# A change to a kernel

A Trainium2 kernel in Tile. Each change is traced through the code before it is run; then its result is given, and at the end why.

## The inputs

From the reference program:

~~~python
D_MODEL = 1024
BATCH = 1
SEQ = 256
DEPTH = 1
CTX_LEN = 256
GRID_W = 64
EPS = 1e-6
N_MOD = 6
GDN_HEADS = 8
GDN_HEAD_DIM = 128
GDN_WIDTH = GDN_HEADS * GDN_HEAD_DIM
GDN_CHUNK = 64
CONV_SIZE = 3
GLA_HEADS = 4
GLA_KEY_DIM = D_MODEL // 2
GLA_VALUE_DIM = D_MODEL
GLA_DK = GLA_KEY_DIM // GLA_HEADS
GLA_DV = GLA_VALUE_DIM // GLA_HEADS
GLA_GATE_RANK = 16
GLA_GATE_NORMALIZER = 16.0
GLA_CHUNK = 64
N_EXPERTS = 32
TOP_K = 4
D_EXPERT = D_MODEL
SWIGLU_LIMIT = 7.0
SWIGLU_ALPHA = 1.702
MOE_BLOCK = 128
IN_SPLITS = (GDN_WIDTH, GDN_WIDTH, GDN_WIDTH, GDN_WIDTH, 2 * GDN_HEADS, 2 * GDN_HEADS,
             GLA_KEY_DIM, GLA_KEY_DIM, GLA_VALUE_DIM, GLA_VALUE_DIM, 2 * GLA_GATE_RANK, 2 * D_MODEL)
D_IN = 4 * GDN_WIDTH + 4 * GDN_HEADS + 2 * GLA_KEY_DIM + 2 * GLA_VALUE_DIM + 2 * GLA_GATE_RANK + 2 * D_MODEL
F32 = jnp.float32
_first_inputs = first_inputs
_narrow_inputs = first_inputs
D_MIX = D_MODEL
N_HEADS_A = 8
HEAD_DIM_A = 64
Q_BLOCK = 128
N_HEADS_B = 8
def setup_inputs(seed=0):
    out = dict(first_inputs(seed))
    for name, value in second_inputs(seed + 1).items():
        if name != "x":
            out[name + "_2"] = value
    return out
def setup_inputs(seed=0):
    import zlib
    import numpy as np
    out = dict(_drawn_inputs(seed))
    spreads = {}
    factors = {'q_lat_norm_2': 4.714, 'conv_b_2': 6.953}
    for name, (base, spread) in spreads.items():
        noise = np.random.default_rng([zlib.crc32(name.encode()), seed]).standard_normal(out[name].shape)
        drawn = base * np.exp(spread * noise) if base else spread * noise
        out[name] = __import__('jax').numpy.asarray(drawn.astype(out[name].dtype))
    for name, factor in factors.items():
        out[name] = (out[name] * factor).astype(out[name].dtype)
    return out
~~~

## The kernel

This version passes the check below. Parts that the changes do not touch are left out, as marked.

~~~python
import itertools
from contextlib import ExitStack, nullcontext
import concourse.bass as bass
import concourse.tile as tile
from concourse import mybir
F32 = mybir.dt.float32
F32R = mybir.dt.float32r
I32 = mybir.dt.int32
U32 = mybir.dt.uint32
AF = mybir.ActivationFunctionType
OP = mybir.AluOpType
PSUM = bass.MemoryType.PSUM
DRAM = bass.MemoryType.DRAM
P = 128
# ... lines 15 to 20 left out
    K = Ctx()
    K.tc, K.nc, K.I, K.es = tc, tc.nc, I, es
    nc = K.nc
    K.const = es.enter_context(tc.tile_pool(name="const", reuse_waits="tile", bufs=1))
    K.dram = es.enter_context(tc.tile_pool(name="scratch", bufs=1, space=DRAM))
    c = K.const
    jp = c.tile([P, P], F32, name="jp")
    nc.gpsimd.iota(jp, pattern=[[1, P]], base=0, channel_multiplier=-1, allow_small_or_imprecise_dtypes=True)
    K.ident = c.tile([P, P], F32, name="ident")
    nc.vector.tensor_scalar(K.ident, jp, 0.0, None, op0=OP.is_equal)
    K.upT = c.tile([P, P], F32, name="upT")
    nc.vector.tensor_scalar(K.upT, jp, 0.0, None, op0=OP.is_ge)
    K.loT = c.tile([P, P], F32, name="loT")
    nc.vector.tensor_scalar(K.loT, jp, 0.0, None, op0=OP.is_le)
    K.ones = c.tile([P, P], F32, name="ones")
    nc.vector.memset(K.ones, 1.0)
    return K
def split(K, src, hi, lo, lo_eng=None):
    K.nc.scalar.activation(hi, src, AF.Copy)
    (lo_eng or K.nc.vector).tensor_sub(lo, src, hi)
# ... lines 41 to 54 left out
    for _ in range(3):
# ... lines 56 to 75 left out
def pre(K, dbg=None):
# ... lines 77 to 79 left out
    K.psum_es = ExitStack()
    psum = K.psum_es.enter_context(tc.tile_pool(name="psum", reuse_waits="tile", bufs=1, space=PSUM))
    K.psum = psum
# ... lines 83 to 94 left out
    K.nmg = vecs[:, 16:24]
    K.gateb = vecs[:, 24:32]
    K.outg = c.tile([P, 3], F32, name="outg")
# ... lines 98 to 106 left out
    K.wsp = es.enter_context(tc.tile_pool(name="wsp", reuse_waits="tile", bufs=1))
# ... lines 108 to 115 left out
    K.csP = csP
    K.modT = c.tile([P, 2, 2, 8], F32, name="modT")
    K.modD = K.dram.tile([2, 2048], F32, name="modD")
# ... lines 119 to 149 left out
    K.h_es = ExitStack()
# ... lines 151 to 153 left out
    K.hh, K.hl = hh, hl
# ... lines 155 to 170 left out
    K.sc1 = c.tile([P, 2, 8], F32, name="sc1")
# ... lines 172 to 181 left out
    K.ring = ring
    K.early = early
    K.early_es = pe
    K.pre_es = es
    K.G = G
    K.mod_steps = mod_steps
def bcast_rows(nc, eng, out, src, n, parts=P):
    eng.dma_start(out, dap(src, 0, [[0, parts], [1, n]]))
def gates(K, dbg=None):
    tc, nc, I, c, psum = K.tc, K.nc, K.I, K.pc, K.psum
    K.pads = []
    K.gdn_es = ExitStack()
# ... lines 194 to 200 left out
    K.npad = 0
    es = ExitStack()
    gp = es.enter_context(tc.tile_pool(name="gp", reuse_waits="tile", bufs=1, side="right"))
    K.taps = c.tile([P, 216], F32, name="taps")
# ... lines 205 to 220 left out
    K.gr = c.tile([64, 512], F32, name="gr")
# ... lines 222 to 227 left out
    K.beta = c.tile([P, 2, 4, 8], F32, name="beta")
# ... lines 229 to 263 left out
    pg = K.G()
    nc.tensor.matmul(pg[:, 0:32], K.upT, gs[:, 0], start=True, stop=False, skip_group_check=True)
    nc.tensor.matmul(pg[:, 32:64], K.loT, gs[:, 1], start=False, stop=True, skip_group_check=True)
    K.gc = c.tile([P, 64], F32, name="gc")
    nc.vector.tensor_copy(K.gc, pg[:, 0:64])
    K.ngc = c.tile([P, 64], F32, name="ngc")
# ... lines 270 to 274 left out
    K.gD = K.dram.tile([64, P], F32, name="gD")
    nc.sync.dma_start(K.gD, grow)
    sel = gp.tile([P, 2, P], F32, name="sel")
    nc.vector.tensor_copy(sel[:, 0, :], K.ident[:, 127:128].to_broadcast([P, P]))
    nc.vector.tensor_copy(sel[:, 1, :], K.ident[:, 0:1].to_broadcast([P, P]))
    pl = K.G()
    nc.tensor.matmul(pl[:, 0:32], sel[:, 0, :], K.gc[:, 0:32], start=True, stop=False, skip_group_check=True)
    nc.tensor.matmul(pl[:, 32:64], sel[:, 1, :], K.gc[:, 32:64], start=False, stop=True, skip_group_check=True)
    K.gl = c.tile([P, 64], F32, name="gl")
    nc.scalar.activation(K.gl, pl[:, 0:64], AF.Exp)
    K.kds = c.tile([P, 64], F32, name="kds")
    nc.vector.tensor_sub(K.kds, pl[:, 0:64], K.gc)
    nc.scalar.activation(K.kds, K.kds, AF.Exp)
    K.neg = c.tile([P, 64], F32, name="neg")
    nc.scalar.activation(K.neg, K.gc, AF.Exp)
    nc.vector.tensor_scalar(K.neg, K.neg, -1.0, None, op0=OP.mult)
    K.isd = c.tile([P, 2], F32, name="isd")
    for d in range(2):
        nc.vector.tensor_reduce(K.isd[:, d:d + 1],
                                K.ident.rearrange("p (h d x) -> p d h x", d=2, x=16)[:, d],
                                axis=mybir.AxisListType.XY, op=OP.add)
    es.close()
    K.gpool = K.gdn_es.enter_context(tc.tile_pool(name="gdn", reuse_waits="tile", bufs=1, side="right"))
    K.oaD = K.dram.tile([P, 8, 2, P], F32, name="oaD")
    K.aq = c.tile([P, 2, 8], F32, name="aq")
    K.ABt = K.gpool.tile([P, 2, 2, 2, 4, P], F32, name="AB")
    K.AB = [K.ABt[:, x] for x in range(2)]
    nc.gpsimd.memset(K.ABt, 0.0)
def conv_silu(K, src, n_tok, ct, out, eng):
    nc = K.nc
    pl, pc = K.pads[K.npad % 2]
# ... lines 306 to 323 left out
def wsplit(K, src, n, eng=None):
# ... lines 325 to 329 left out
def gdn_pair(K, pr):
# ... lines 331 to 343 left out
    for hh in range(2):
# ... lines 345 to 369 left out
        for t in range(2):
            nc.tensor.matmul(pn[:, t:t + 1], sq[:, t * P:(t + 1) * P], K.ones[:, 0:1], start=(t == 0), stop=(t == 1),
                             skip_group_check=True)
# ... lines 373 to 394 left out
    for hh, H in enumerate(heads):
        h = H.h
        pg = K.G()
# ... lines 398 to 428 left out
    X = gp.tile([P, 2, 512], F32, name="X", bufs=1)
# ... lines 430 to 446 left out
    nc.scalar.activation(X[:, 1].rearrange("p (b a) -> p b a", a=32), Y.rearrange("p a b -> p b a"), AF.Copy)
    for c in range(2):
        cs = slice(c * 64, c * 64 + 64)
        SQ.dma_start(solD[0, cs], X[cs, 0])
        SQ.dma_start(dap(solD, P * 512 + c * 512, [[1024, 64], [1, 512]]), X[cs, 1])
# ... lines 452 to 458 left out
    for hh, H in enumerate(heads):
        H.T = [K.AB[d][:, hh, d] for d in range(2)]
        H.U = [K.AB[1 - d][:, hh, d] for d in range(2)]
    yield
def gdn_levels(K, heads):
    nc, gp = K.nc, K.gpool
    mt, A = heads[0].mt2, K.AB
    def T(d, p, c, n):
        return A[d][p:p + n, :, d, :, c:c + n]
    def U(d, p, c, n):
        return A[1 - d][p:p + n, :, d, :, c:c + n]
    def bank():
        return K.psum.tile([P, 2, 4, 64], F32, name="sc", bufs=2)
    pairs = [(0, 0, 32), (0, 64, 96), (1, 32, 0), (1, 96, 64)]
    px = bank()
    for d, s, r in pairs:
        for h in range(2):
            for t in range(4):
                nc.tensor.matmul(px[r:r + 32, h, t, 0:32], mt[s:s + 32, h, d, t, r:r + 32], T(d, s, s, 32)[:, h, t],
                                 start=True, stop=True, skip_group_check=True)
# ... lines 479 to 482 left out
    for d, s, r in pairs:
        for h in range(2):
            for t in range(4):
                u = U(d, r, r, 32)[:, h, t]
                nc.tensor.matmul(pz[r:r + 32, h, t, 0:32], u, x[r:r + 32, h, t], start=True, stop=True, skip_group_check=True)
                nc.tensor.matmul(pw[s:s + 32, h, t, 0:32], x[r:r + 32, h, t], u, start=True, stop=True, skip_group_check=True)
    for d, s, r in pairs:
        nc.scalar.activation(A[d][r:r + 32, :, d, :, s:s + 32], pz[r:r + 32, :, :, 0:32], AF.Copy, scale=-1.0)
        nc.scalar.activation(A[1 - d][s:s + 32, :, d, :, r:r + 32], pw[s:s + 32, :, :, 0:32], AF.Copy, scale=-1.0)
    for d, s, r in ((0, 0, 64), (1, 64, 0)):
        px = bank()
        for h in range(2):
            for t in range(4):
                nc.tensor.matmul(px[r:r + 64, h, t], mt[s:s + 64, h, d, t, r:r + 64], T(d, s, s, 64)[:, h, t],
                                 start=True, stop=True, skip_group_check=True)
# ... lines 498 to 500 left out
        for h in range(2):
            for t in range(4):
                nc.tensor.matmul(pz[s:s + 64, h, t], x[r:r + 64, h, t], U(d, r, r, 64)[:, h, t],
                                 start=True, stop=True, skip_group_check=True)
        nc.scalar.activation(A[1 - d][s:s + 64, :, d, :, r:r + 64], pz[s:s + 64], AF.Copy, scale=-1.0)
def gdn_scan(K, heads):
# ... lines 507 to 511 left out
    S = [None] * 4
    for i in range(4):
# ... lines 514 to 517 left out
        else:
            pk = bank()
            for c, ((H, d), t) in enumerate(zip(chains, ts)):
                nc.tensor.matmul(pk[:, c, :], H.kT[:, t * P:(t + 1) * P], S[c], start=True, stop=True, skip_group_check=True)
            ws = []
            for c, ((H, d), t) in enumerate(zip(chains, ts)):
# ... lines 524 to 528 left out
        for c, ((H, d), t) in enumerate(zip(chains, ts)):
            nc.tensor.matmul(pv[:, c, :], H.U[d][:, t, :], ws[c], start=True, stop=True, skip_group_check=True)
        if i < 3:
            pS = bank()
            vks = []
            for c, ((H, d), t) in enumerate(zip(chains, ts)):
# ... lines 535 to 537 left out
        if i >= 2:
            vns = []
            for c, ((H, d), t) in enumerate(zip(chains, ts)):
# ... lines 541 to 543 left out
        if i < 3:
            for c, ((H, d), t) in enumerate(zip(chains, ts)):
                nc.tensor.matmul(pS[:, c, :], H.kt[:, t, :], vks[c], start=True, stop=True, skip_group_check=True)
        if i >= 2:
            for c, ((H, d), t) in enumerate(zip(chains, ts)):
                o = po[:, c // 2, t, :]
                nc.tensor.matmul(o, H.qg[:, d, t, :], S[c], start=(i == 2 and c == 0), stop=False, skip_group_check=True)
                nc.tensor.matmul(o, H.at[:, d, t, :], vns[c], start=False, stop=(i == 3 and c == 3), skip_group_check=True)
        if i < 3:
            for c in range(4):
                sn = gp.tile([P, P], F32, name="S", bufs=6)
                if i == 0:
                    nc.scalar.activation(sn, pS[:, c, :], AF.Copy)
                else:
                    nc.vector.scalar_tensor_tensor(sn, S[c], K.gl[:, cols[c]:cols[c] + 1], pS[:, c, :], op0=OP.mult, op1=OP.add)
                S[c] = sn
# ... lines 560 to 563 left out
def gdn(K, dbg=None):
    K.glaD = K.dram.tile([P, 4, 2816], F32, name="glaD")
    K.actD = K.dram.tile([P, 4, 2, 1024], F32, name="actD")
    K.mp = K.gpool
# ... lines 568 to 588 left out
def lat_act(K, i, cg):
    nc = K.nc
    th = K.wsp.tile([P, 2, 256], F32, name="la", bufs=2)
    st = K.wsp.tile([P, 2, 256], F32, name="la", bufs=2) if i < 2 else th
# ... lines 593 to 598 left out
def gla_proj(K, h, to=None):
    nc, psum = K.nc, K.psum
    D = K.glaD[:, h]
    def out(ps, n, c0):
# ... lines 603 to 607 left out
        t = K.wsp.tile([P, 512], F32, name="la", bufs=2)
# ... lines 609 to 617 left out
def gla_gates(K, b):
    nc, gp, I = K.nc, K.gpool, K.I
    if b == 0:
        K.wga = []
        for d, s in enumerate("fb"):
# ... lines 623 to 640 left out
    for i, l in enumerate(ls):
# ... lines 642 to 656 left out
def tok_proj(K, col, tiles, done):
# ... lines 658 to 664 left out
    pss = [K.psum.tile([P, 512], F32, name="pj", bufs=2) for _ in range(len(tiles) // 2)]
    for k4 in range(2):
        hi = K.wsp.tile([P, 4, 256], F32R, name="whi", bufs=2)
        lo = K.wsp.tile([P, 4, 256], F32R, name="wlo", bufs=2)
        split(K, ws[k4], hi, lo)
        for t in tiles:
            o = pss[t // 2][:, t % 2 * 256:t % 2 * 256 + 256]
            ts = slice(t * P, (t + 1) * P)
            for kk in range(4):
# ... lines 674 to 676 left out
                mm3(nc, o, K.hh[:, k, ts], K.hl[:, k, ts], hi[:, kk, :], lo[:, kk, :], first, last, skip_group_check=True)
    for t in tiles:
        done(t, pss[t // 2][:, t % 2 * 256:t % 2 * 256 + 256])
def gla(K, dbg=None):
# ... lines 681 to 688 left out
    K.ob = K.mo.tile([P, 2, 4, 256], F32, name="ob", tag="x1")
# ... lines 690 to 703 left out
    for h in range(4):
# ... lines 705 to 711 left out
        for d in range(2):
# ... lines 713 to 718 left out
            nc.vector.tensor_sub(x, g[:, 0:2], g[:, 0:2, :, ri:ri + 1].to_broadcast([P, 2, 2, 64]))
# ... lines 720 to 726 left out
            B = g[:, 0:2, bi[0], bi[1]:bi[1] + 1].to_broadcast([P, 2, 64])
# ... lines 728 to 737 left out
            nc.vector.tensor_sub(kd.rearrange("p t s i -> p t (s i)"), last.to_broadcast([P, 4, P]),
# ... lines 739 to 749 left out
            S = None
            for i in range(4):
                t = CH[d][i]
                if i >= 2:
                    pa = K.G()
                    for sb in range(2):
                        nc.tensor.matmul(pa[sb * 64:sb * 64 + 64, sb * 64:sb * 64 + 64], k1[:, t, sb, :], q1[:, t, sb, :],
                                         start=True, stop=True, skip_group_check=True)
                    nc.tensor.matmul(pa[s0 * 64:s0 * 64 + 64, s1 * 64:s1 * 64 + 64], xx[:, 1, t, :], xx[:, 0, t, :],
                                     start=False, stop=True, skip_group_check=True)
# ... lines 760 to 763 left out
                    nc.gpsimd.affine_select(out=a, in_=a, pattern=[[st, P]], compare_op=OP.is_ge, fill=0.0, base=0,
                                            channel_multiplier=-st)
                    o = po[:, t * 256:(t + 1) * 256]
                    nc.tensor.matmul(o, qg[:, t].rearrange("p s i -> p (s i)"), S, start=(d == 0 and i == 2), stop=False,
                                     skip_group_check=True)
                    nc.tensor.matmul(o, a, v[:, t, :], start=False, stop=(d == 1 and i == 3), skip_group_check=True)
                if i < 3:
                    pS = psum.tile([P, 512], F32, name="sc", bufs=2)
                    nc.tensor.matmul(pS[:, :256], kdt[:, i, :], v[:, t, :], start=True, stop=True)
                    sn = gp.tile([P, 256], F32, name="S", bufs=6)
                    if i == 0:
                        nc.scalar.activation(sn, pS[:, :256], AF.Copy)
                    else:
                        nc.vector.scalar_tensor_tensor(sn, S, gl[:, t:t + 1], pS[:, :256], op0=OP.mult, op1=OP.add)
                    S = sn
# ... lines 779 to 793 left out
def norm_a(K):
# ... lines 795 to 797 left out
    K.na = []
# ... lines 799 to 804 left out
    for t in range(2):
        for h4 in range(2):
            junk = K.wsp.tile([P, 512], F32, name="la", bufs=2)
# ... lines 808 to 816 left out
def merge(K, rc, dbg=None):
    tc, nc, I, psum, c = K.tc, K.nc, K.I, K.psum, K.const
    es = ExitStack()
    mp = es.enter_context(tc.tile_pool(name="merge", reuse_waits="tile", bufs=1, side="right"))
    K.mp = mp
    gt = mp.tile([P, 2, 1024], F32, name="gt")
    xl = mp.tile([P, 2, 1024], F32, name="xl")
    g1 = mp.tile([P, 1024], F32, name="g1")
    feats = [[mp.tile([P, 8, 256], F32R, name="yT0" + n) for n in "hl"]]
    y = mp.tile([P, 2, 1024], F32, name="y")
    feats.append([mp.tile([P, 8, 256], F32R, name="yT1" + n) for n in "hl"])
    K.wload = []
    wpools = iter(K.rings[:2] + [K.ring] * 3 + K.rings[2:7] + [K.ring] * 2)
    def out_proj(name, lhs_hi, lhs_lo, order, done):
        pss = {}
        for n, k4 in order:
            if n not in pss:
                pss[n] = [psum.tile([P, 512], F32, name=("pj", "sc")[n], bufs=2) for _ in range(2)]
            wpool = next(wpools)
            src = I[name][0, k4 * 512:(k4 + 1) * 512, n * 512:(n + 1) * 512].rearrange("(k p) n -> p k n", p=P)
            with tc.issue_after(K.wload[-1]) if K.wload else nullcontext():
                if wpool is K.ring:
                    ws = [wpool.tile([P, 2, 512], F32, name="w") for _ in range(2)]
# ... lines 840 to 847 left out
            for k2 in range(2):
                hi = K.wsp.tile([P, 2, 512], F32R, name="whi", bufs=2)
                lo = K.wsp.tile([P, 2, 512], F32R, name="wlo", bufs=2)
                split(K, ws[k2], hi, lo)
# ... lines 852 to 864 left out
    def to_feat(src, scale, yTh, yTl):
        for k in range(8):
# ... lines 867 to 871 left out
            nc.vector.scalar_tensor_tensor(yTl[:, k, :], p[:, :256], sc, yTh[:, k, :], op0=OP.mult, op1=OP.subtract)
        return yTh, yTl
    for br in range(2):
        if br:
            gt = mp.tile([P, 2, 1024], F32, name="gt")
        nc.gpsimd.dma_start(gt, K.actD[:, 2 + br])
        if br == 0:
# ... lines 879 to 882 left out
        def done(t, n, ps):
            ns = slice(n * 512, (n + 1) * 512)
            if br == 0:
# ... lines 886 to 889 left out
        out_proj(("w_out_a", "w_out_b")[br], *yT, N_OUTER, done)
    route_consts(K, rc)
    half = rc.tile([P, 1], F32, name="half")
    nc.vector.memset(half, 0.5)
    yT = to_feat(lambda t, k: y[:, t, k * P:(k + 1) * P], lambda k: half,
                 *(mp.tile([P, 8, 256], F32R, name="yT0" + n) for n in "hl"))
    nc.gpsimd.dma_start(xl, I["x"].rearrange("o (t p) d -> p (o t) d", p=P))
    nc.gpsimd.dma_start(g1, dap(K.modD, 0, [[0, P], [1, 1024]]))
    gf = mp.tile([P, 2, 1024], F32, name="gf", tag="gt")
    nc.gpsimd.dma_start(gf[:, 0, :], dap(K.modD, 2048, [[0, P], [1, 1024]]))
    bcast_rows(nc, nc.gpsimd, gf[:, 1, :], I["norm_ffn_g"], 1024)
    K.x1 = K.mo.tile([P, 2, 1024], F32, name="x1")
    K.h2 = K.mo.tile([P, 2, 1024], F32, name="h2")
    K.g2 = K.mo.tile([P, 512], F32, name="g2")
    for dh in range(2):
        nc.gpsimd.dma_start(K.g2[dh * 64:dh * 64 + 64, :], dap(K.modD, 3072 + dh * 512, [[0, 64], [1, 512]]))
    G = gf[:, 0, :]
    nc.vector.scalar_tensor_tensor(G, G, 1.0, gf[:, 1, :], op0=OP.add, op1=OP.mult)
    ss = K.ss2 = rc.tile([P, 2, 2], F32, name="ss2")
    K.sh2 = K.mo.tile([P, 1024], F32, name="rows", bufs=2)
# ... lines 910 to 913 left out
        nc.vector.tensor_add(K.x1[:, t, ns], K.x1[:, t, ns], xl[:, t, ns])
        nc.vector.tensor_mul(K.h2[:, t, ns], K.x1[:, t, ns], G[:, ns])
        nc.scalar.activation(gf[:, 1, ns], K.x1[:, t, ns], AF.Square, accum_out=ss[:, t, n:n + 1])
    out_proj("w_out", *yT, K_OUTER, done)
    if dbg and "h2" in dbg:
        nc.sync.dma_start(dbg["h2"].rearrange("(t p) d -> p t d", p=P), K.h2)
        nc.sync.dma_start(dbg["x1"].rearrange("(t p) d -> p t d", p=P), K.x1)
# ... lines 921 to 926 stand in the diff
    nc, I = K.nc, K.I
    def bank():
        return K.psum.tile([P, 512], F32, name="mod", bufs=1)
    post_vecs(K, rc, bank)
    wr = rc.tile([P, 8, NE], F32, name="wr")
# ... lines 932 to 945 stand in the diff
    ih = K.ident.rearrange("p (i h e) -> p i e h", i=2, h=2)
    nc.vector.tensor_add(sel, ih[:, 0], ih[:, 1])
    pb = bank()
# ... lines 949 to 955 stand in the diff
        def T(name, *shape, dt=F32):
# ... lines 957 to 963 stand in the diff
        self.h2T = [mp.tile([P, 8, P], F32, name="xT", bufs=2) for _ in range(2)]
    def logits(self, t, n):
        nc, K = self.nc, self.K
        p = self.psum.tile([P, 512], F32, name="y", bufs=2)
        for kk in range(4):
            nc.tensor.transpose(p[:, kk * P:(kk + 1) * P], K.h2[:, t, (n * 4 + kk) * P:(n * 4 + kk + 1) * P], K.ident)
        nc.scalar.activation(self.h2T[t][:, n * 4:n * 4 + 4, :], p.rearrange("p (k n) -> p k n", k=4), AF.Copy)
        for k in range(n * 4, n * 4 + 4):
            nc.tensor.matmul(self.pl[:, t * NE:(t + 1) * NE], self.h2T[t][:, k, :], K.rc[0][:, k, :],
                             start=(t == 0 and k == 0), stop=(t == 1 and k == 7), skip_group_check=True)
    def scale(self, t):
        nc, ss = self.nc, self.K.ss2
        sq = self.rc.tile([P, 1], F32, name="sq2", bufs=2)
        nc.vector.tensor_add(sq, ss[:, t, 0:1], ss[:, t, 1:2])
        nc.vector.tensor_scalar(sq, sq, 1.0 / 1024, EPS, op0=OP.mult, op1=OP.add)
        rsqrt(self.K, self.rc, self.rs2[:, t:t + 1], sq, 1)
    def scaled(self, t, n):
        K, ns = self.K, slice(n * 512, (n + 1) * 512)
        return self.nc.vector.scalar_tensor_tensor(K.h2[:, t, ns], K.h2[:, t, ns], self.rs2[:, t:t + 1], K.sh2[:, ns],
                                                   op0=OP.mult, op1=OP.add)
    def top(self, t):
        K, nc, lg, A = self.K, self.nc, self.lg[:, t, :], self.A[:, t, :]
        _, br, _, _, iof, _, _ = K.rc
        nc.vector.scalar_tensor_tensor(lg, self.pl[:, t * NE:(t + 1) * NE], self.rs2[:, t:t + 1], br, op0=OP.mult, op1=OP.add)
# ... lines 988 to 996 stand in the diff
            self.nc.tensor.matmul(self.pc[:, o * NE:(o + 1) * NE], a, self.A[:, t, :], start=(t == 0 and o == 0),
                                  stop=(t == 1 and o == 2), skip_group_check=True)
    def slots(self):
        nc, pc, slot = self.nc, self.pc, self.slot
        nc.vector.scalar_tensor_tensor(slot, pc[:, :2 * NE].rearrange("p (t e) -> p t e", t=2), 1.0, self.A, op0=OP.add,
                                       op1=OP.mult)
        nc.vector.tensor_scalar(slot, slot, 1.0, None, op0=OP.subtract)
    def weights(self):
# ... lines 1005 to 1008 left out
        nc.vector.tensor_mul(Pw, lg, self.A)
        nc.vector.tensor_reduce(ps, Pw, axis=mybir.AxisListType.X, op=OP.add)
        nc.vector.reciprocal(ps, ps)
        nc.vector.tensor_mul(Pw, Pw, ps[:, :, None].to_broadcast([P, 2, NE]))
        nc.vector.tensor_copy(cnt[:, :NE], pc[:, 2 * NE:3 * NE])
        nc.vector.tensor_reduce(self.cmax, pc[:, 2 * NE:3 * NE], axis=mybir.AxisListType.X, op=OP.max)
        nc.vector.tensor_copy(cnt[:, NE:], self.cmax)
def moe(K, rc, dbg=None):
    tc, nc, I, c = K.tc, K.nc, K.I, K.const
    es = ExitStack()
    psum = es.enter_context(tc.tile_pool(name="psum3", reuse_waits="tile", bufs=1, space=PSUM))
    mp = es.enter_context(tc.tile_pool(name="moe", reuse_waits="tile", bufs=1))
    h2, x1 = K.h2, K.x1
    def tr():
        return psum.tile([P, 512], F32, name="tr", bufs=1)
# ... lines 1024 to 1031 stand in the diff
    def load_to(n, pinned=False):
        while nload[0] < min(n, len(chunks)):
            e, kind, k = chunks[nload[0]]
            w = K.rings[nload[0] % len(K.rings)].tile([P, 2048], F32, name="w")
            if kind == "gu":
                dma = nc.sync.dma_start(w, I["w_gu"][0, e, k * P:(k + 1) * P, :])
            else:
                dma = nc.sync.dma_start(w.rearrange("p (k n) -> p k n", k=2),
# ... lines 1040 to 1048 left out
    wr, br, bgu, bdn, iof, ups, sel = K.rc
    R = router(K, rc, psum, mp)
# ... lines 1051 to 1053 left out
    K.rows2 = post_row(K, "final_norm_g"), post_row(K, "norm_mix_pre_2")
# ... lines 1055 to 1058 left out
    def expert_act(pg, pl):
        a = mp.tile([P, 512], F32, name="ga")
        nc.vector.tensor_scalar(a, pg, 7.0, None, op0=OP.min)
        th = mp.tile([P, 512], F32, name="th")
        nc.scalar.activation(th, a, AF.Tanh, scale=0.851)
        b = mp.tile([P, 512], F32, name="gb")
        nc.vector.tensor_scalar(b, pl, -7.0, 7.0, op0=OP.max, op1=OP.min)
        nc.vector.scalar_tensor_tensor(b, b, 1.0, a, op0=OP.add, op1=OP.mult)
        nc.vector.scalar_tensor_tensor(b, th, 1.0, b, op0=OP.add, op1=OP.mult)
        return b
    def act_T(b):
# ... lines 1070 to 1072 left out
        aT = mp.tile([P, 4, P], F32, name="aT", tag="th")
        nc.scalar.activation(aT, p.rearrange("p (f n) -> p f n", f=4), AF.Copy, scale=0.5)
        return aT
    xTs, PwT, outs = {}, {}, {}
    def gather(g):
        S = mp.tile([P, 2, 2, CAP], F32, name="S", bufs=2)
        SP = mp.tile([P, 2, 2, CAP], F32, name="SP", bufs=1)
        xT = mp.tile([P, 8, 2, CAP], F32, name="xT", bufs=2)
        xTs[g] = xT
# ... lines 1082 to 1088 stand in the diff
                R.scaled(1, 1)
            for k4 in range(2):
                p = tr() if g else psum.tile([P, 512], F32, name="y", bufs=2)
                for kk in range(4):
                    for t in range(2):
                        k = k4 * 4 + kk
                        nc.tensor.matmul(p[:, kk * P:kk * P + m * CAP], h2[:, t, k * P:(k + 1) * P],
                                         S[:, t, e0:e1].rearrange("p e c -> p (e c)"), start=(kk == 0 and t == 0),
                                         stop=(kk == 3 and t == 1), skip_group_check=True)
                nc.scalar.activation(xT[:, k4 * 4:k4 * 4 + 4, e0:e1],
                                     p.rearrange("p (k e c) -> p k e c", k=4, e=2)[:, :, :m], AF.Copy)
            if e0 == 0:
                yield
        w = mp.tile([P, 2, P], F32, name="PwT", bufs=3)
        PwT[g] = w
        for t in range(2):
            nc.vector.tensor_mul(SP[:, t], S[:, t], Pw[:, t, g * 2:g * 2 + 2, None].to_broadcast([P, 2, CAP]))
        p = tr()
        for t in range(2):
            nc.tensor.transpose(p[:, t * P:(t + 1) * P], SP[:, t].rearrange("p e c -> p (e c)"), K.ident)
        nc.scalar.activation(w, p[:, :2 * P].rearrange("p (t n) -> p t n", t=2), AF.Copy)
# ... lines 1110 to 1126 stand in the diff
                for half in range(2):
# ... lines 1128 to 1135 stand in the diff
            load_to(nload[0] + 1)
            for kk in range(2):
                k = k2 * 2 + kk
                for dh in range(2):
                    nc.tensor.matmul(po[dh * CAP:(dh + 1) * CAP, :], aT[:, k % 4, (k // 4) * CAP:(k // 4 + 1) * CAP],
                                     w[:, kk * 1024 + dh * 512:kk * 1024 + dh * 512 + 512],
                                     start=(k == 0), stop=(k == 7), skip_group_check=True)
        if e % 2 == 0:
            outs[e // 2] = mp.tile([P, 1024], F32, name="o", bufs=2)
        for dh in range(2):
            hs = slice(dh * CAP, (dh + 1) * CAP)
            nc.vector.tensor_mul(outs[e // 2][e % 2 * CAP:(e % 2 + 1) * CAP, dh * 512:(dh + 1) * 512], po[hs], K.g2[hs])
    def combine(es_):
        if es_[0] == 0:
            p = tr()
            P2 = mp.tile([P, 2, 4, NE], F32, name="P2", tag="S", bufs=2)
            nc.vector.tensor_copy(P2, Pw[:, :, None, :].to_broadcast([P, 2, 4, NE]))
            for t in range(2):
                nc.tensor.transpose(p[:, t * P:(t + 1) * P], P2[:, t].rearrange("p q e -> p (q e)"), K.ident)
            PT = mp.tile([P, 2, P], F32, name="PT", tag="S", bufs=2)
            nc.scalar.activation(PT, p[:, :256].rearrange("p (t n) -> p t n", t=2), AF.Copy)
            for q in range(2):
                hs = slice(q * 64, q * 64 + NE)
                tc.keep_in_program_order(nc.vector.tensor_mul(bdn[hs, :], bdn[hs, :], K.g2[hs, :]))
        for t in range(2):
            ps = [psum.tile([P, 512], F32, name="y", bufs=2) for _ in range(2)]
            if es_[0] == 0:
                for dh in range(2):
                    hs = slice(dh * 64, dh * 64 + NE)
                    nc.tensor.matmul(ps[dh], PT[hs, t, :], bdn[hs, :], start=True, stop=False)
            g, hs = es_[0] // 2, slice(es_[0] % 2 * CAP, (es_[-1] % 2 + 1) * CAP)
# ... lines 1167 to 1170 left out
    accs = {0: biases(0)}
# ... lines 1172 to 1174 left out
    R.scale(1)
    R.top(1)
    R.count()
    tc.keep_in_program_order(R.scaled(1, 0))
    R.slots()
    g0 = gather(0)
    next(g0)
# ... lines 1182 to 1190 stand in the diff
                post_load(K, "w_in_2", *spec, ahead=True)
            over(K, mp, psum, tr, expert_act, act_T, cnt, slot, Pw, iof, add_y)
        if e == 2:
            tc.keep_in_program_order(nc.vector.tensor_mul(K.rows2[1], K.rows2[1], K.rows2[0]))
        for es_ in COMBINE.get(e, ()):
            combine(es_)
        if e % 2 == 0 and e + 2 < NE:
            for _ in gather(e // 2 + 1):
                pass
    es.close()
def over(K, mp, psum, tr, expert_act, act_T, cnt, slot, Pw, iof, add_y):
    tc, nc, I = K.tc, K.nc, K.I
    m = nc.values_load(cnt[0:1, NE:NE + 1], min_val=0, max_val=256)
    op = ExitStack()
    with tc.If(m > CAP):
        with tc.tile_pool(name="over", reuse_waits="tile", bufs=1) as vp:
            with tc.For_i(0, NE) as e:
                n = nc.values_load(cnt[0:1, bass.ds(e, 1)], min_val=0, max_val=256)
                with tc.If(n > CAP):
                    se = vp.tile([P, 2, 2], F32, name="se")
# ... lines 1211 to 1220 stand in the diff
                        p = tr()
                        for k in range(8):
                            for t in range(2):
                                nc.tensor.matmul(p[:, k * CAP:(k + 1) * CAP], K.h2[:, t, k * P:(k + 1) * P], S[:, t],
                                                 start=(k == 0 and t == 0), stop=(k == 7 and t == 1), skip_group_check=True)
                        nc.scalar.activation(xT, p.rearrange("p (k c) -> p k c", k=8), AF.Copy)
                        pg = psum.tile([P, 512], F32, name="pg", bufs=2)
                        pl = psum.tile([P, 512], F32, name="pl", bufs=2)
                        for k in range(8):
                            for pp, off in ((pg, 0), (pl, 1024)):
                                for half in range(2):
# ... lines 1232 to 1235 left out
                                    nc.tensor.matmul(pp[half * CAP:(half + 1) * CAP, :], xT[:, k, :], w,
                                                     start=(k == 0), stop=(k == 7), skip_group_check=True)
                        for pp, off in ((pg, 0), (pl, 1024)):
                            bias = vp.tile([P, 512], F32, name="o")
                            for half in range(2):
                                src = I["b_gu"][0, bass.ds(e, 1), off + half * 512:off + half * 512 + 512]
                                nc.sync.dma_start(bias[half * CAP:(half + 1) * CAP, :], src.to_broadcast([CAP, 512]))
                            nc.vector.tensor_add(pp, pp, bias)
                        aT = act_T(expert_act(pg, pl))
                        po = psum.tile([P, 512], F32, name="po", bufs=1)
                        for k in range(8):
                            for dh in range(2):
# ... lines 1248 to 1250 left out
                                nc.tensor.matmul(po[dh * CAP:(dh + 1) * CAP, :], aT[:, k % 4, (k // 4) * CAP:(k // 4 + 1) * CAP],
                                                 w, start=(k == 0), stop=(k == 7), skip_group_check=True)
                        o = vp.tile([P, 512], F32, name="o")
                        nc.vector.tensor_mul(o, po, K.g2)
                        for t in range(2):
# ... lines 1256 to 1259 left out
                            for dh in range(2):
                                hs = slice(dh * CAP, (dh + 1) * CAP)
# ... lines 1262 to 1265 left out
def post_consts():
# ... lines 1267 to 1272 left out
    cs = np.stack([np.cos(ang), np.sin(ang)], axis=1).astype(np.float32)
    return {"tab_dist": (-d).astype(np.float32), "tab_mult": lm, "tab_rope": cs}
def post_vecs(K, pool, tr):
# ... lines 1276 to 1280 left out
    for i, parts in enumerate(([kp("q_lat_norm_2"), kp("kv_lat_norm_2"), kp("conv_b_2")], [cw2[0:66]], [cw2[66:132]],
# ... lines 1282 to 1293 left out
    K.gq2, K.gkv2, K.cb2 = out[0][:, 0:3], out[0][:, 3:5], out[0][:, 5:49]
    K.sh2c = out[3]
    taps = [[o[:, i:i + 1] for i in range(66)] for o in out[1:3]]
    K.tap2 = [sum(taps, [])[i * 44:(i + 1) * 44] for i in range(3)]
def post_row(K, name, n=1024):
# ... lines 1299 to 1301 left out
def post_row_pair(K, a, b):
    r = K.mo.tile([P, 1024], F32, name="rows", bufs=2)
    for i, n in enumerate((a, b)):
# ... lines 1305 to 1307 left out
    K.rn = getattr(K, "rn", -1) + 1
    return K.rings[K.rn % 7].tile([P, 2048], F32, name="w")
def post_load(K, name, k0, kc, col, n, ahead=False):
    key = name, k0, kc, col, n
    if key in K.ahead:
        return K.ahead.pop(key)
# ... lines 1314 to 1316 left out
    if ahead:
        K.ahead[key] = w, wv
    return w, wv
def post(K, dbg=None):
    tc, nc, I, c = K.tc, K.nc, K.I, K.const
    es = ExitStack()
    psum = es.enter_context(tc.tile_pool(name="psum4", bufs=1, space=PSUM, reuse_waits="tile"))
    sp = es.enter_context(tc.tile_pool(name="post", bufs=1, reuse_waits="tile"))
    wsp = es.enter_context(tc.tile_pool(name="wsp2", bufs=1, reuse_waits="tile"))
# ... lines 1326 to 1331 left out
    def rstd(parts, D):
        ss = small(len(parts))
        for i, a in enumerate(parts):
# ... lines 1335 to 1344 left out
    def feat(xs, n, hi, lo, t, k0, tag, scale=None):
        for k in range(0, n, 4):
            p = bank(tag)
            for i in range(4):
# ... lines 1349 to 1351 left out
                else:
                    nc.tensor.matmul(o, a, scale, start=(i == 0), stop=(i == 3), skip_group_check=True)
            pv = p.rearrange("p (k n) -> p k n", k=4)
            ks, ts = slice(k0 + k, k0 + k + 4), slice(t * P, (t + 1) * P)
            nc.scalar.activation(hi[:, ks, ts], pv, AF.Copy)
            nc.vector.tensor_sub(lo[:, ks, ts], pv, hi[:, ks, ts])
    def wpair(n):
        return (wsp.tile([P, n], F32R, name="whi", tag="whi", bufs=K.wpair_n),
                wsp.tile([P, n], F32R, name="wlo", tag="wlo", bufs=K.wpair_n))
    def ring():
        return post_ring(K)
    def tok_mm(name, k_n, col, n, hi, lo, outs):
        kk = 2048 // n
        for k0 in range(0, k_n, kk):
            kc = min(kk, k_n - k0)
            w, _ = post_load(K, name, k0, kc, col, n)
            k2 = 0
            while k2 < kc:
                s = min(1024 // n, kc - k2)
                h_, l_ = wpair(1024)
                split(K, w[:, k2 * n:(k2 + s) * n], h_[:, :s * n], l_[:, :s * n])
# ... lines 1373 to 1389 left out
    s1, s2, r1, r2, rr = (sp.tile([P, 2], F32, name="st", bufs=5) for _ in range(5))
# ... lines 1391 to 1405 left out
    for t in range(2):
        dg = sp.tile([P, P], F32, name="dg", bufs=2)
        nc.vector.tensor_scalar(dg, K.ident, rr[:, t:t + 1], None, op0=OP.mult)
        nc.tensor.matmul(prr[:, t * P:(t + 1) * P], K.ones, dg, start=(t == 0), stop=(t == 1), skip_group_check=True)
# ... lines 1410 to 1422 left out
    for col, n in ((1536, 512), (2048, 160)):
        ps = [bank("pj") for _ in range(2)]
# ... lines 1425 to 1429 left out
    for c0, n, g, k0 in ((0, 3, K.gq2, 0), (384, 2, K.gkv2, 3)):
# ... lines 1431 to 1437 left out
        for k in range(n):
# ... lines 1439 to 1442 left out
            nc.vector.scalar_tensor_tensor(cl[:, k0 + k, :], p[:, :256], g[:, k:k + 1], ch[:, k0 + k, :], op0=OP.mult,
                                           op1=OP.subtract)
    qk = ap.tile([P, 8, 256], F32, name="qk")
    for j2 in range(4):
        _, wv = post_load(K, "w_in_2", 0, 8, j2 * 256, 256)
        for jj in range(2):
# ... lines 1449 to 1451 left out
            split(K, wv[:, :, jj * P:(jj + 1) * P], hv, lv)
# ... lines 1453 to 1457 left out
    ps = [bank("pj") for _ in range(2)]
# ... lines 1459 to 1461 left out
    def attend(br, h, po, den, qT, kT, vv):
        ps = bank("sc")
        for t in range(2):
            nc.tensor.matmul(ps[:, t * 256:(t + 1) * 256], qT[:, t * P:(t + 1) * P], kT, start=(t == 0), stop=(t == 1),
                             skip_group_check=True)
# ... lines 1467 to 1469 left out
        if br == 0:
# ... lines 1471 to 1476 left out
        nc.vector.tensor_reduce(nm, src, axis=mybir.AxisListType.X, op=OP.max)
# ... lines 1478 to 1487 left out
        for t in range(2):
            for j in range(2):
                nc.tensor.matmul(po[:, t, h % 4, :], pT[:, j, t * P:(t + 1) * P], vv[:, j, :],
                                 start=(h % 4 == 0 and t == 0 and j == 0), stop=(h % 4 == 3 and t == 1 and j == 1),
                                 skip_group_check=True)
    def branch(br, args, oo, halves=range(2)):
        for h4 in halves:
            po = psum.tile([P, 2, 4, 64], F32, name="po", bufs=2)
            den = ap.tile([P, 2, 4], F32, name="den", bufs=2)
            for h in range(h4 * 4, h4 * 4 + 4):
                attend(br, h, po, den, *args(h))
            nc.vector.reciprocal(den, den)
            c0 = h4 * 256
            for t in range(2):
                nc.vector.tensor_mul(oo[:, t, c0:c0 + 256].rearrange("p (h n) -> p h n", n=64), po[:, t],
                                     den[:, t, :, None].to_broadcast([P, 4, 64]))
    gab = post_row_pair(K, "out_norm_a_2", "out_norm_b_2")
    gffn = row("norm_ffn_pre_2")
    def branch_feat(br, oo, tag):
        g = gab[:, br * 512:(br + 1) * 512]
        for t in range(2):
# ... lines 1509 to 1512 left out
            feat(xs, 4, hi, lo, t, br * 4, tag)
# ... lines 1514 to 1530 left out
    for hh in range(2):
        hs = slice(hh * 4, hh * 4 + 4)
        ps = [bank("pj") for _ in range(2)]
# ... lines 1534 to 1536 left out
        ps = [bank("pj") for _ in range(2)]
# ... lines 1538 to 1542 left out
        for t in range(2):
            cos = rope[:, t, 0, None, :].to_broadcast([P, 4, 16])
            sin = rope[:, t, 1, None, :].to_broadcast([P, 4, 16])
            do_rope(qc[:, t, hs, 64:80], qc[:, t, hs, 80:96], cos, sin, qc[:, t, hs, 64:80], qc[:, t, hs, 80:96], 4)
            if hh == 0:
# ... lines 1548 to 1550 left out
                nc.vector.tensor_copy(kc[:, t, :, 64:96], kr[:, None, :].to_broadcast([P, HA, 32]))
    def args1(h):
        qkT = ap.tile([96, 2, 256], F32, name="qkT", bufs=2)
        p = bank("pj")
        for i, src in enumerate((qc, kc)):
# ... lines 1556 to 1564 left out
    def accs(tags):
        return [[psum.tile([P, 512], F32, name=tags[n], bufs=2) for n in range(2)] for t in range(2)]
    def down_w(name, k2, pairs):
# ... lines 1568 to 1570 left out
        for kk in range(2):
            split(K, w[:, kk * 1024:(kk + 1) * 1024], *pairs[kk])
        return pairs
    def down(acc, name, k2, lhs_hi, lhs_lo):
        pairs = down_w(name, k2, [wpair(1024) for _ in range(2)])
# ... lines 1576 to 1581 left out
    def down_last(acc, name, k2, lhs, pairs):
        pairs = down_w(name, k2, pairs[:2]) + down_w(name, k2 + 1, pairs[2:])
        for t in range(2):
            ts = slice(t * P, (t + 1) * P)
            for n in range(2):
                ns = slice(n * 512, (n + 1) * 512)
                for k, (h_, l_) in enumerate(pairs):
# ... lines 1589 to 1599 left out
    acc = accs(("pj", "sc"))
# ... lines 1601 to 1603 left out
    for i, n in enumerate(("norm_mix_post_2", "norm_ffn_post_2")):
# ... lines 1605 to 1625 left out
        nc.vector.tensor_scalar(dg, K.ident, r, None, op0=OP.mult)
# ... lines 1627 to 1641 left out
    acc = accs(("po", "sc"))
    w3 = I["w_up_2"].rearrange("o (k p) n -> p (o k) n", p=P)
    prev = None
    for c2 in range(11):
        us = {}
        for gv in range(2):
# ... lines 1648 to 1650 left out
            for cc in range(2):
# ... lines 1652 to 1654 left out
                split(K, wv[:, :, cc * P:(cc + 1) * P], hv, lv)
# ... lines 1656 to 1666 left out
        for cc in range(2):
# ... lines 1668 to 1670 left out
            split(K, g, gh[:, cc, :], gl[:, cc, :])
# ... lines 1672 to 1675 left out
    pairs = [wpair(1024) for _ in range(2)] + [tiles[:2], tiles[2:]]
# ... lines 1677 to 1689 left out
def build(tc, I, out):
    with ExitStack() as es:
        K = setup(tc, I, es)
        K.out = out
# ... lines 1694 to 1698 left out
        K.mo = es.enter_context(tc.tile_pool(name="mo", reuse_waits="tile", bufs=1, side="right"))
        K.wpair_n = 2
        K.rings = []
# ... lines 1702 to 1709 left out
        rc = ex.enter_context(tc.tile_pool(name="rc", reuse_waits="tile", bufs=1, side="right"))
# ... lines 1711 to 1713 left out
        for _ in range(9):
# ... lines 1715 to 1742 left out
~~~

## The check

Each version is built for the chip and then run in the instruction-level simulator with its race detector on. The run must end, and the outputs must be finite and agree with the reference within bounds. A version can fail by a data race, a semaphore race, a deadlock, NaN or inf, wrong values, a read of memory that it has not written, or a refusal by the build. The simulator fills memory that was never written with NaN and refuses most reads of bytes that still belong to an earlier tile. Tile gives a tile its slot at its first write; tiles of one tag take their slots in the order in which the code first writes them, while other ready work may be reordered; a deadlock over slots is found when the kernel is built.

## Change 1, to the kernel above

~~~diff
--- before.py
+++ after.py
@@ -921,6 +921,7 @@
     es.close()
 NE = 32
 CAP = 64
+ALONE = 0, 31
 COMBINE = {e: [(e - 3, e - 2)] for e in range(3, 30, 2)}
 COMBINE.update({30: [(28, 29), (30,)], 31: [(31,)]})
 def route_consts(K, rc):
@@ -932,14 +933,16 @@
     nc.gpsimd.dma_start(wr, I["w_router"].rearrange("o (k p) e -> p (o k) e", p=P))
     br = rc.tile([P, NE], F32, name="br")
     bcast_rows(nc, nc.gpsimd, br, I["b_router"], NE)
-    bgu = rc.tile([P, 512], F32, name="bgu")
+    bgu = K.wsp.tile([P, 512], F32, name="la", bufs=2)
     for q in range(4):
         nc.gpsimd.dma_start(bgu[q * NE:(q + 1) * NE, :], I["b_gu"][0, :, q * 512:(q + 1) * 512])
+    bgh, bgl = (rc.tile([P, 512], F32R, name=n) for n in ("bgh", "bgl"))
+    split(K, bgu, bgh, bgl)
     bdn = rc.tile([P, 512], F32, name="bdn")
     for q in range(2):
         nc.gpsimd.dma_start(bdn[q * 64:q * 64 + NE, :], I["b_down"][0, :, q * 512:(q + 1) * 512])
-    iof = rc.tile([P, 256], F32, name="iof")
-    nc.gpsimd.iota(iof, pattern=[[1, 256]], base=0, channel_multiplier=0, allow_small_or_imprecise_dtypes=True)
+    iof = rc.tile([P, CAP], F32, name="iof")
+    nc.gpsimd.iota(iof, pattern=[[1, CAP]], base=0, channel_multiplier=0, allow_small_or_imprecise_dtypes=True)
     ups = rc.tile([P, P], F32, name="ups")
     nc.vector.tensor_sub(ups, K.upT, K.ident)
     sel = rc.tile([P, NE, 2], F32, name="sel")
@@ -949,7 +952,7 @@
     for k in range(8):
         nc.tensor.matmul(pb[:, :NE], K.sh2c[:, k:k + 1].to_broadcast([P, P]), wr[:, k, :], start=(k == 0), stop=(k == 7))
     nc.vector.tensor_add(br, pb[:, :NE], br)
-    K.rc = wr, br, bgu, bdn, iof, ups, sel
+    K.rc = wr, br, (bgh, bgl), bdn, iof, ups, sel
 class router:
     def __init__(self, K, rc, psum, mp):
         self.K, self.nc, self.rc, self.psum, self.mp = K, K.nc, rc, psum, mp
@@ -957,7 +960,7 @@
             return rc.tile([P, *shape], dt, name=name)
         self.lg, self.m8, self.idx, self.idf = T("lg", 2, NE), T("top", 2, 8), T("idx", 2, 8, dt=U32), T("idf", 2, 8)
         self.A, self.slot, self.Pw, self.ps = T("A", 2, NE), T("slot", 2, NE), T("Pw", 2, NE), T("ps", 2)
-        self.eq, self.rs2 = T("eq", 2, 4, NE), T("rs2", 2)
+        self.eq, self.rs2 = T("eq", 4, NE), T("rs2", 2)
         self.cnt, self.cmax = T("cnt", NE + 1, dt=I32), T("cmax", 1)
         self.pl = psum.tile([P, 512], F32, name="po", bufs=1)
         self.pc = psum.tile([P, 512], F32, name="tr", bufs=1)
@@ -988,9 +991,9 @@
         nc.vector.max(out=self.m8[:, t, :], in_=lg)
         nc.vector.max_index(out=self.idx[:, t, :], in_max=self.m8[:, t, :], in_values=lg)
         nc.vector.tensor_copy(self.idf[:, t, :], self.idx[:, t, :])
-        nc.vector.tensor_tensor(self.eq[:, t], iof[:, None, :NE].to_broadcast([P, 4, NE]),
+        nc.vector.tensor_tensor(self.eq, iof[:, None, :NE].to_broadcast([P, 4, NE]),
                                 self.idf[:, t, :4, None].to_broadcast([P, 4, NE]), op=OP.is_equal)
-        return nc.vector.tensor_reduce(A, self.eq[:, t].rearrange("p j e -> p e j"), axis=mybir.AxisListType.X, op=OP.add)
+        return nc.vector.tensor_reduce(A, self.eq.rearrange("p j e -> p e j"), axis=mybir.AxisListType.X, op=OP.add)
     def count(self):
         K, ups = self.K, self.K.rc[5]
         for t, o, a in ((0, 0, ups), (0, 1, K.ones), (0, 2, K.ones), (1, 1, ups), (1, 2, K.ones)):
@@ -1024,8 +1027,10 @@
     wq = {}
     chunks = []
     for e in range(NE):
-        for k in range(8):
+        for k in range(0 if e in ALONE else 2, 8):
             chunks.append((e, "gu", k))
+        if e + 1 < NE and e + 1 not in ALONE:
+            chunks += [(e + 1, "gu", 0), (e + 1, "gu", 1)]
         for k in range(4):
             chunks.append((e, "dn", k))
     nload = [0]
@@ -1082,7 +1087,7 @@
         for e0, e1 in ((0, 1), (1, 2)) if g == 0 else ((0, 2),):
             m = e1 - e0
             for t in range(2):
-                nc.vector.tensor_tensor(S[:, t, e0:e1], iof[:, None, :CAP].to_broadcast([P, m, CAP]),
+                nc.vector.tensor_tensor(S[:, t, e0:e1], iof[:, None, :].to_broadcast([P, m, CAP]),
                                         slot[:, t, g * 2 + e0:g * 2 + e1, None].to_broadcast([P, m, CAP]), op=OP.is_equal)
             if (g, e0) == (0, 0):
                 R.scaled(0, 1)
@@ -1110,17 +1115,20 @@
     def biases(e):
         pg = psum.tile([P, 512], F32, name="pg", bufs=2)
         pl = psum.tile([P, 512], F32, name="pl", bufs=2)
-        se = mp.tile([P, 2, CAP], F32, name="se", bufs=2)
+        se = mp.tile([P, 2, CAP], F32R, name="se", bufs=2)
         nc.gpsimd.tensor_copy(se, sel[:, e, :, None].to_broadcast([P, 2, CAP]))
         for i, pp in enumerate((pg, pl)):
             q = slice(i * 2 * NE, (i + 1) * 2 * NE)
-            nc.tensor.matmul(pp, se[q].rearrange("p h c -> p (h c)"), bgu[q, :], start=True, stop=False,
-                             skip_group_check=True)
+            for j, part in enumerate(bgu):
+                nc.tensor.matmul(pp, se[q].rearrange("p h c -> p (h c)"), part[q, :], start=(j == 0), stop=False,
+                                 skip_group_check=True)
         return pg, pl
-    def expert(e):
+    def up(e, ks):
         xT = xTs[e // 2][:, :, e % 2, :]
-        pg, pl = accs.pop(e) if e in accs else biases(e)
-        for k in range(8):
+        if e not in accs:
+            accs[e] = biases(e)
+        pg, pl = accs[e]
+        for k in ks:
             w = wq.pop((e, "gu", k))
             load_to(nload[0] + 1)
             for pp, off in ((pg, 0), (pl, 1024)):
@@ -1128,8 +1136,17 @@
                     hs = slice(half * CAP, (half + 1) * CAP)
                     nc.tensor.matmul(pp[hs, :], xT[:, k, :], w[:, off + half * 512:off + half * 512 + 512],
                                      start=False, stop=(k == 7), skip_group_check=True)
-        b = expert_act(pg, pl)
+    def expert(e):
+        up(e, range(0 if e in ALONE else 2, 8))
+        ahead = e + 1 < NE and e + 1 not in ALONE
+        b = expert_act(*accs.pop(e))
+        for _ in g0:
+            pass
+        if ahead:
+            up(e + 1, (0,))
         aT = act_T(b)
+        if ahead:
+            up(e + 1, (1,))
         po = psum.tile([P, 512], F32, name="po", bufs=1)
         for k2 in range(4):
             w = wq.pop((e, "dn", k2))
@@ -1182,9 +1199,6 @@
     R.weights()
     for e in range(NE):
         expert(e)
-        if e == 0:
-            for _ in g0:
-                pass
         if e == 30:
             K.ahead = {}
             for spec in ((0, 4, 1536, 512), (4, 4, 1536, 512), (0, 8, 2048, 160), (0, 8, 0, 256)):
@@ -1211,10 +1225,11 @@
                     nc.vector.tensor_copy(se[:, :, 0:1], slot[:, :, bass.ds(e, 1)])
                     nc.vector.tensor_copy(se[:, :, 1:2], Pw[:, :, bass.ds(e, 1)])
                     for b in range(1, 4):
+                        nc.vector.tensor_scalar(se[:, :, 0:1], se[:, :, 0:1], float(CAP), None, op0=OP.subtract)
                         S = vp.tile([P, 2, CAP], F32, name="S")
                         SP = vp.tile([P, 2, 2, CAP], F32, name="SP")
                         for t in range(2):
-                            nc.vector.tensor_scalar(S[:, t], iof[:, b * CAP:(b + 1) * CAP], se[:, t, 0:1], None, op0=OP.is_equal)
+                            nc.vector.tensor_scalar(S[:, t], iof, se[:, t, 0:1], None, op0=OP.is_equal)
                             nc.vector.tensor_scalar(SP[:, t], S[:, t, None, :].to_broadcast([P, 2, CAP]), se[:, t, 1:2], None,
                                                     op0=OP.mult)
                         xT = vp.tile([P, 8, CAP], F32, name="xT")
~~~

### Trace

1. The hunks, in order:
 - `ALONE = 0, 31` is a new constant.
 - `route_consts`: `bgu` moves to `K.wsp` tag `la`. `bgh` and `bgl` (F32R, [P,512]) enter `rc`. `iof` shrinks from 256 to 64 columns.
 - `K.rc[2]` becomes a pair.
 - `router.eq` loses its `t` axis, and `top` follows.
 - `chunks` is reordered.
 - `gather` uses all of `iof`.
 - `biases`: `se` is F32R, with two matmuls per bank (`pg`, `pl`).
 - `expert` is divided into `up` and `expert`, and the rest of `g0` is drained inside.
 - The main loop loses the `g0` drain.
 - `over` subtracts CAP from `se[:, :, 0:1]` on each `b`.

2. `bgu` in tag `la`. Other tiles of that tag are [P,2,256] and [P,512] F32, 2048 B each, so the slot size does not grow. Four DMAs write rows 0-31, 32-63, 64-95 and 96-127, which is all 128 rows, before `split(K, bgu, bgh, bgl)` reads them. Could `wsp` be closed by then? `route_consts(K, rc)` stands in `merge` before `out_proj("w_out", ...)`, which still takes `whi` from `K.wsp`, so the pool is open. `moe` reads only `bgh` and `bgl`, so nothing refers to the `la` slot after the split. One printed earlier user, `junk` in `norm_a`, is local scratch. Tile makes the DMA wait for its slot's release, and nothing printed makes that release depend on the later gpsimd queue.

3. Space in `rc`, per partition. Before: bgu 2048 + iof 1024 + eq 2·4·32·4 = 1024, in all 4096. After: 4096 for the pair + 256 + 512 = 4864. Growth is 768 B. The total cannot be formed from the printed lines.

4. Engines and dtypes. `split` writes F32R through ScalarE Copy and a VectorE subtract, the form already used for weights. New is `nc.gpsimd.tensor_copy(se, sel[...])` with an F32R output. Source and destination are both SBUF, so the ban on GpSimd in PSUM is not met. The values are 0 and 1, exact under any rounding. Both matmul operands, `se[q]` and `part[q, :]`, are F32R, so dtypes are not mixed within one instruction. The Trainium skill does not say whether a GpSimd copy counts as a proper F32R producer for the builder, so a small doubt stays.

5. Bias accumulation. For i=0, q = 0:64; for i=1, q = 64:128, and both operands start at the same partition. Output is 128 partitions × 512 fp32 = 2 KiB, one bank. j=0 has `start=True`: it clears the bank's bits over all four quadrants and overwrites. j=1 has `start=False` and adds. Then `xT` matmuls into `pp[hs, :]` add on set bits. Does a second start wipe the first part? No: `start=(j == 0)`. The sum hi+lo restores the bias closely. Both parts use the same row range, so the page's warning about different row tiles in one bank does not arise between them. The move to a full 128-row contraction comes afterwards. In that move the bias uses K=64 and the expert matmuls K=128, in the row ranges they had before, and the skill's TensorE page says MATMULs start and complete in program order.

6. Is `eq` still safe with one buffer? `top(0)` writes `self.eq` and reduces it into A[:,0]; `top(1)` writes it again later. Both are VectorE instructions on a tile whose accesses Tile tracks, so write-after-read is ordered. Shapes: [P,4,32] against `iof[:, None, :NE]` broadcast, and rearrange "p j e -> p e j" on a 3-D tile. No printed line uses another `eq`.

7. `iof`. `top` needs 32 columns, `gather` 64 and `over` 64 now, so no printed access exceeds 64. In `over`, for slot s: b=1 compares s−64 with 0..63 (s in 64..127); b=2 compares s−128; b=3 compares s−192. These match the old `iof[:, b*CAP:(b+1)*CAP]`. An unselected token has slot (x+1)·0−1 = −1, which becomes −65 and less, never a match. Is `se` refreshed for each expert? Yes: both halves are copied after `se = vp.tile(...)` inside the loop. The subtraction touches column 0:1, so the weights in 1:2 stay. It is in place on VectorE, element for element, and the following compares read it as a scalar operand through a tracked tile. The DRAIN does not make such a read safe, but Tile supplies the wait.

8. Chunk order against use.
 - e=0 emits gu 0..7, then (1,gu,0), (1,gu,1), then dn 0..3: 14.
 - e=1 emits gu 2..7, (2,gu,0), (2,gu,1), dn: 12.
 - e=30 emits gu 2..7, none ahead, dn: 10.
 - e=31 emits 8+4 = 12.
 - Total 14 + 29·12 + 10 + 12 = 384 = 32·12, as before.

 Uses: `expert(0)` pops gu 0..7, then `up(1,(0,))`, `up(1,(1,))`, then dn 0..3. `expert(1)` pops 2..7, then 2's 0 and 1, then dn. `expert(30)` has `ahead` false; `expert(31)` pops 0..7. Each pop is the next chunk and is paired with one `load_to(nload[0] + 1)`, so prefetch distance and ring reuse are unchanged. A missing key in `wq.pop` is excluded by the equal order. After `expert(30)`, 372 chunks are used, as before, so the `post_load(..., ahead=True)` calls meet the rings in the same state.

9. PSUM for `pg`/`pl`, bufs=2. In `expert(e)`, `accs.pop(e)` goes to `expert_act`, and then `up(e+1,(0,))` creates the pair for e+1. It takes the slots of e−1, whose reads by `expert_act` came a whole expert earlier. Two pairs are live at most. Is a pair open when `over` takes `pg` and `pl` inside its `If`? `over` runs at e=30, where 31 in ALONE keeps `ahead` false and `accs` has no 31. The second `up(e+1, (1,))` finds `accs[e+1]` and does not start anew. For k=0..7 across the two experts only k=7 carries stop. `act_T` between the partial groups cannot clear their bits: live tiles do not share a bank.

10. Who writes `xT` for the ahead trip? For e=0, `for _ in g0: pass` finishes `xT[..., 1]` before `up(1,(0,))`. For e=1, `up(2)` needs `xTs[1]`, made by `gather(1)` after `expert(0)`. For e=29, `up(30)` needs `xTs[15]`, made after `expert(28)`. With bufs=2, `gather(2)` after `expert(2)` replaces `xTs[0]`, last read by expert 1. On later calls `g0` is exhausted. The closure name `g0` is assigned before the first `expert` call.

11. Draining `g0` before `act_T(b)`: `p = tr()` with bufs=1 is transposed into and copied to `w` before any later `tr` tile is written. `b` in tag `gb` is only rewritten by the next expert. `aT` shares tag `th`, and `th` was last read in `expert_act`. `R.weights()` precedes the loop, so `Pw` is ready for SP. The `se` tag with bufs=2 alternates: e+1 takes the slot of e−1, whose bias matmuls are past. No wait cycle appears.

12. Weighing. No fault was found. The riskiest new access is the early `up(e + 1, (0,))`, which reads `xT` and opens a second accumulator pair. It is closed by `for _ in g0: pass` before it and by `ahead = e + 1 < NE and e + 1 not in ALONE`, which keeps the pair closed at `over`. What stays open is the 768 B growth and builder acceptance of an F32R tile written by GpSimd. The forecast is a pass.

Verdict before the run: it passes the check (chance of passing: 86 in 100).

### Result

The version passed the check. It also gave the right result on a Trainium2 chip.

## Why change 1 passed

A near version read memory that it had not written, or went out of bounds:

~~~text
RuntimeError: Attempt to read data for sbuf tensor xT_7677 (id: 1104) accessed memory that's potentially conflicting with
  - xT_7572 (line 967, 
~~~

From that version to this one:

~~~diff
--- before.py
+++ after.py
@@ -1141,4 +1141,6 @@
         ahead = e + 1 < NE and e + 1 not in ALONE
         b = expert_act(*accs.pop(e))
+        for _ in g0:
+            pass
         if ahead:
             up(e + 1, (0,))
@@ -1198,7 +1200,4 @@
     for e in range(NE):
         expert(e)
-        if e == 0:
-            for _ in g0:
-                pass
         if e == 30:
             K.ahead = {}
~~~

The delicate point is `up(1, (0,))`, now called inside `expert(0)`. It multiplies `xTs[0][:, :, 1, :]`. `g0 = gather(0)` with `next(g0)` writes only the `e0 = 0` half of that `xT` and stops at `yield`. The second half is written when `g0` resumes. `for _ in g0: pass` stands before `up(e + 1, (0,))`, so every byte is written, in program order, before the read, and Tile can order the two.

In the near version the same drain stood in the main loop after `expert(e)`. `up(1, (0,))` was then traced while half 1 had no writer. The message names an `xT` read that conflicts with an older `xT` tile. The older tile is a router tile: by the line numbers in the diff's hunk headers, line 967 of the changed file is the `self.h2T` line. `self.h2T` also uses `mp`, name `xT`, `bufs=2`, and both shapes take 4096 B per partition, so the unwritten half of the gather tile still belongs to `h2T`.

Deciding rule: for most reads, a tile's bytes must be written by its own tile before the code reads them. It comes from the check's text and the message. Before this change the late drain was safe, because `expert(0)` read only half 0 and `expert(1)` came after the drain. The near version on a chip: not run.

The trace in hindsight. The forecast was right. Step 10 decided it: `for _ in g0: pass` fills `xT[..., 1]` before the ahead trip. It did not see that `h2T` shares the `xT` tag, whose bytes the message names.

Step 11 is false in "only rewritten by the next expert": at e = 30 `over` calls `expert_act` and also writes `gb`, harmlessly, after `expert(30)`. The other numbers recount: 384 chunks, 372 after `expert(30)`, 768 B growth.

The pass settles both doubts left in step 12, the growth and the F32R tile written by GpSimd. Step 2 called `junk` "local scratch" with its later lines left out, and step 11 relied on the lines of `act_T` that are left out (1070 to 1072).

To carry over. When work of a later step is pulled ahead of a generator's remaining trips, find which part of the tile each `yield` leaves unwritten and check that the generator is drained before the first early read of that part.
